# Rework of the start phase: norm factor kept in PSUM, modulation pieces moved to one PSUM region, first weight splits and GEMMs interleaved per k

A Trainium2 kernel in Tile, reviewed for correctness before it was run.

## The reference

~~~python
import jax, jax.numpy as jnp
from jax import lax
import numpy as np
D_MODEL = 1024
BATCH = 1
SEQ = 512
DEPTH = 2
GRID_W = 64
CTX_LEN = 256
A_WIDTH = 512
B_WIDTH = 512
A_CONV = 3
B_CONV = 31
AB_IN = 3 * A_WIDTH + 2 * B_WIDTH
AB_OUT = A_WIDTH + B_WIDTH
N_HEADS = 16
N_KV_HEADS = 4
HEAD_DIM = 64
Q_GROUP = N_HEADS // N_KV_HEADS
Q_W = N_HEADS * HEAD_DIM
KV_W = N_KV_HEADS * HEAD_DIM
WINDOW = 128
BLOCK = 128
ROPE_THETA = 10000.0
D_FF = 2816
FFN_CONV = 3
EPS = 1e-6
NEG_INF = -1e30
N_EVEN = (DEPTH + 1) // 2
N_ODD = DEPTH // 2
kernel_name = 'hybrid_conv_swa_diffusion_block'
def rmsnorm(x, g):
    xf = x.astype(jnp.float32)
    y = xf * lax.rsqrt(jnp.mean(xf * xf, axis=-1, keepdims=True) + EPS)
    return (y * g.astype(jnp.float32)).astype(x.dtype)
def layernorm(x, g, b):
    xf = x.astype(jnp.float32)
    mu = jnp.mean(xf, axis=-1, keepdims=True)
    var = jnp.mean(jnp.square(xf - mu), axis=-1, keepdims=True)
    y = (xf - mu) * lax.rsqrt(var + EPS)
    return (y * g.astype(jnp.float32) + b.astype(jnp.float32)).astype(x.dtype)
def modulate(x, shift, scale):
    return x * (1.0 + scale) + shift
def adaln(cond, w_mod, b_mod):
    m = jax.nn.silu(cond) @ w_mod + b_mod
    return jnp.split(m, 6, axis=-1)
def dwconv(x, w):
    k = w.shape[0]
    return lax.conv_general_dilated(
        x, w[:, None, :], window_strides=(1,), padding=[(k // 2, k // 2)],
        dimension_numbers=('NWC', 'WIO', 'NWC'), feature_group_count=x.shape[-1])
def axial_rope_tables(length):
    rows = length // GRID_W
    row = jnp.repeat(jnp.arange(rows), GRID_W).astype(jnp.float32)
    col = jnp.tile(jnp.arange(GRID_W), rows).astype(jnp.float32)
    n_freq = HEAD_DIM // 4
    inv_freq = ROPE_THETA ** (-jnp.arange(n_freq, dtype=jnp.float32) / n_freq)
    ang = jnp.concatenate([row[:, None] * inv_freq, col[:, None] * inv_freq], axis=-1)
    return jnp.cos(ang)[:, None, :], jnp.sin(ang)[:, None, :]
def apply_rope(x, cos, sin):
    xf = x.astype(jnp.float32)
    x1, x2 = jnp.split(xf, 2, axis=-1)
    return jnp.concatenate([x1 * cos - x2 * sin, x2 * cos + x1 * sin], axis=-1).astype(x.dtype)
def sink_softmax(logits, sink):
    full = jnp.concatenate([logits, jnp.broadcast_to(sink, logits.shape[:-1] + (1,))], axis=-1)
    return jax.nn.softmax(full, axis=-1)[..., :-1]
def conv_mixers(h, w_in, conv_a, conv_b, conv_b_bias, ln_g, ln_b, w_out):
    p = h @ w_in
    g_b, g_c, u_a, v_b, gate_b = jnp.split(
        p, [A_WIDTH, 2 * A_WIDTH, 3 * A_WIDTH, 3 * A_WIDTH + B_WIDTH], axis=-1)
    y_a = g_b * dwconv(g_c * u_a, conv_a)
    u = v_b * jax.nn.sigmoid(gate_b)
    u = dwconv(u, conv_b) + conv_b_bias
    y_b = jax.nn.silu(layernorm(u, ln_g, ln_b))
    return jnp.concatenate([y_a, y_b], axis=-1) @ w_out
def windowed_gqa(h, hc, w_qkv, w_o, sinks, need_ctx_out):
    bsz, length, _ = h.shape
    n_ctx = hc.shape[1]
    scale = HEAD_DIM ** -0.5
    q, k, v = jnp.split(h @ w_qkv, [Q_W, Q_W + KV_W], axis=-1)
    q = q.reshape(bsz, length, N_HEADS, HEAD_DIM)
    k = k.reshape(bsz, length, N_KV_HEADS, HEAD_DIM)
    v = v.reshape(bsz, length, N_KV_HEADS, HEAD_DIM)
    cos, sin = axial_rope_tables(length)
    q = apply_rope(q, cos, sin) * scale
    k = apply_rope(k, cos, sin)
    kc, vc = jnp.split(hc @ w_qkv[:, Q_W:], [KV_W], axis=-1)
    kc = kc.reshape(bsz, n_ctx, N_KV_HEADS, HEAD_DIM)
    vc = vc.reshape(bsz, n_ctx, N_KV_HEADS, HEAD_DIM)
    sink = sinks.astype(jnp.float32).reshape(1, N_KV_HEADS, Q_GROUP, 1, 1)
    nblk = length // BLOCK
    qb = q.reshape(bsz, nblk, BLOCK, N_KV_HEADS, Q_GROUP, HEAD_DIM)
    def band(t):
        tb = t.reshape(bsz, nblk, BLOCK, N_KV_HEADS, HEAD_DIM)
        tp = jnp.pad(tb, ((0, 0), (1, 1), (0, 0), (0, 0), (0, 0)))
        return jnp.concatenate([tp[:, :-2], tp[:, 1:-1], tp[:, 2:]], axis=2)
    k_band, v_band = band(k), band(v)
    blk = jnp.arange(nblk)[:, None, None]
    q_pos = blk * BLOCK + jnp.arange(BLOCK)[None, :, None]
    k_pos = (blk - 1) * BLOCK + jnp.arange(3 * BLOCK)[None, None, :]
    mask = (jnp.abs(q_pos - k_pos) <= WINDOW) & (k_pos >= 0) & (k_pos < length)
    def attend_block(args):
        q_blk, k_blk, v_blk, m = args
        s_loc = jnp.einsum('bqhgd,bshd->bhgqs', q_blk, k_blk).astype(jnp.float32)
        s_loc = jnp.where(m, s_loc, NEG_INF)
        s_ctx = jnp.einsum('bqhgd,bchd->bhgqc', q_blk, kc).astype(jnp.float32)
        p = sink_softmax(jnp.concatenate([s_loc, s_ctx], axis=-1), sink)
        p_loc = p[..., :3 * BLOCK].astype(v_blk.dtype)
        p_ctx = p[..., 3 * BLOCK:].astype(vc.dtype)
        return (jnp.einsum('bhgqs,bshd->bqhgd', p_loc, v_blk)
                + jnp.einsum('bhgqc,bchd->bqhgd', p_ctx, vc))
    out = lax.map(attend_block, (jnp.moveaxis(qb, 1, 0), jnp.moveaxis(k_band, 1, 0),
                                 jnp.moveaxis(v_band, 1, 0), mask))
    y = jnp.moveaxis(out, 0, 1).reshape(bsz, length, Q_W) @ w_o
    yc = None
    if need_ctx_out:
        qc = (hc @ w_qkv[:, :Q_W]).reshape(bsz, n_ctx, N_KV_HEADS, Q_GROUP, HEAD_DIM) * scale
        s = jnp.einsum('bqhgd,bchd->bhgqc', qc, kc).astype(jnp.float32)
        p = sink_softmax(s, sink).astype(vc.dtype)
        yc = jnp.einsum('bhgqc,bchd->bqhgd', p, vc).reshape(bsz, n_ctx, Q_W) @ w_o
    return y, yc
def conv_ffn(h, w_up, conv, w_down):
    u = dwconv(h @ w_up, conv)
    a, g = jnp.split(u, 2, axis=-1)
    return (jax.nn.silu(g) * a) @ w_down
def setup_inputs(seed: int = 0) -> dict:
    key = jax.random.key(seed)
    ks = jax.random.split(key, 22)
    def nrm(k, shape, s):
        return jax.random.normal(k, shape, jnp.float32) * s
    return {
        'x': nrm(ks[0], (BATCH, SEQ, D_MODEL), 1.0),
        'c': nrm(ks[1], (BATCH, D_MODEL), 1.0),
        'ctx': nrm(ks[2], (BATCH, CTX_LEN, D_MODEL), 1.0),
        'c_ctx': nrm(ks[3], (D_MODEL,), 1.0),
        'w_mod': nrm(ks[4], (DEPTH, D_MODEL, 6 * D_MODEL), 0.5 * D_MODEL ** -0.5),
        'b_mod': nrm(ks[5], (DEPTH, 6 * D_MODEL), 0.02),
        'norm_mix': 1.0 + nrm(ks[6], (DEPTH, D_MODEL), 0.02),
        'norm_ffn': 1.0 + nrm(ks[7], (DEPTH, D_MODEL), 0.02),
        'w_in_ab': nrm(ks[8], (N_EVEN, D_MODEL, AB_IN), D_MODEL ** -0.5),
        'conv_a': nrm(ks[9], (N_EVEN, A_CONV, A_WIDTH), A_CONV ** -0.5),
        'conv_b': nrm(ks[10], (N_EVEN, B_CONV, B_WIDTH), B_CONV ** -0.5),
        'conv_b_bias': nrm(ks[11], (N_EVEN, B_WIDTH), 0.02),
        'ln_b_gain': 1.0 + nrm(ks[12], (N_EVEN, B_WIDTH), 0.02),
        'ln_b_bias': nrm(ks[13], (N_EVEN, B_WIDTH), 0.02),
        'w_out_ab': nrm(ks[14], (N_EVEN, AB_OUT, D_MODEL), AB_OUT ** -0.5),
        'w_qkv': nrm(ks[15], (N_ODD, D_MODEL, Q_W + 2 * KV_W), D_MODEL ** -0.5),
        'w_o': nrm(ks[16], (N_ODD, Q_W, D_MODEL), Q_W ** -0.5),
        'sinks': nrm(ks[17], (N_ODD, N_HEADS), 1.0),
        'w_up': nrm(ks[18], (DEPTH, D_MODEL, 2 * D_FF), D_MODEL ** -0.5),
        'w_conv_ffn': nrm(ks[19], (DEPTH, FFN_CONV, 2 * D_FF), FFN_CONV ** -0.5),
        'w_down': nrm(ks[20], (DEPTH, D_FF, D_MODEL), D_FF ** -0.5),
        'final_norm': 1.0 + nrm(ks[21], (D_MODEL,), 0.02),
    }
def reference(x, c, ctx, c_ctx, w_mod, b_mod, norm_mix, norm_ffn, w_in_ab, conv_a, conv_b,
              conv_b_bias, ln_b_gain, ln_b_bias, w_out_ab, w_qkv, w_o, sinks, w_up, w_conv_ffn,
              w_down, final_norm):
    xc = ctx
    for l in range(DEPTH):
        last = l == DEPTH - 1
        sh1, sc1, g1, sh2, sc2, g2 = adaln(c[:, None, :], w_mod[l], b_mod[l])
        csh1, csc1, cg1, csh2, csc2, cg2 = adaln(c_ctx, w_mod[l], b_mod[l])
        h = modulate(rmsnorm(x, norm_mix[l]), sh1, sc1)
        hc = modulate(rmsnorm(xc, norm_mix[l]), csh1, csc1)
        if l % 2 == 0:
            e = l // 2
            y = conv_mixers(h, w_in_ab[e], conv_a[e], conv_b[e], conv_b_bias[e],
                            ln_b_gain[e], ln_b_bias[e], w_out_ab[e])
            yc = None if last else conv_mixers(hc, w_in_ab[e], conv_a[e], conv_b[e], conv_b_bias[e],
                                               ln_b_gain[e], ln_b_bias[e], w_out_ab[e])
        else:
            o = l // 2
            y, yc = windowed_gqa(h, hc, w_qkv[o], w_o[o], sinks[o], not last)
        x = x + g1 * y
        x = x + g2 * conv_ffn(modulate(rmsnorm(x, norm_ffn[l]), sh2, sc2), w_up[l], w_conv_ffn[l], w_down[l])
        if not last:
            xc = xc + cg1 * yc
            xc = xc + cg2 * conv_ffn(modulate(rmsnorm(xc, norm_ffn[l]), csh2, csc2),
                                     w_up[l], w_conv_ffn[l], w_down[l])
    return rmsnorm(x, final_norm)
_drawn_inputs = setup_inputs
def setup_inputs(seed=0):
    import zlib
    import numpy as np
    out = dict(_drawn_inputs(seed))
    spreads = {}
    factors = {'ctx': 23.688,
     'norm_mix': 5.568,
     'norm_ffn': 37.984,
     'conv_b_bias': 64.0,
     'ln_b_gain': 200.0,
     'ln_b_bias': 200.0,
     'sinks': 8.0,
     'final_norm': 20.318,
     'c_ctx': 8.0,
     'w_qkv': 8.0,
     'w_o': 8.0}
    for name, (base, spread) in spreads.items():
        noise = np.random.default_rng([zlib.crc32(name.encode()), seed]).standard_normal(out[name].shape)
        drawn = base * np.exp(spread * noise) if base else spread * noise
        out[name] = __import__('jax').numpy.asarray(drawn.astype(out[name].dtype))
    for name, factor in factors.items():
        out[name] = (out[name] * factor).astype(out[name].dtype)
    return out
~~~

## The kernel before

This version passed the check below.

Parts that the change does not touch are left out, as marked.

~~~python
from collections import deque
from contextlib import ExitStack, contextmanager, nullcontext
from functools import partial
import numpy as np
import concourse.bacc as bacc
import concourse.bass as bass
import concourse.tile as tile
from concourse import mybir
from concourse.bass_utils import run_bass_kernel_spmd
F32 = mybir.dt.float32
BF16 = mybir.dt.bfloat16
F32R = mybir.dt.float32r
I32 = mybir.dt.int32
AF = mybir.ActivationFunctionType
ALU = mybir.AluOpType
PSUM = bass.MemoryType.PSUM
P = 128
DM = 1024
KT = DM // P
SEQ = 512
CTX = 256
GRID_W = 64
C0 = SEQ + 8
T = C0 + CTX
TW = 896
FF = 2816
NF = FF // P
HD = 64
NH = 16
NKV = 4
NB = 4
EPS = 1e-6
NEG = -1e30
SCALE = HD ** -0.5
LAT = (0, SEQ)
CTXS = (C0, T)
HALVES = [(0, SEQ // 2), (SEQ // 2, SEQ)]
CB_TAPS = 31
CB_PAD = 15
CB_W = CB_PAD + SEQ + CB_PAD + CTX + CB_PAD
CB_N = SEQ + CB_PAD + CTX
FEW = 3
DOWNS = {
# ... lines 44 to 46 left out
GROUPS = [list(range(i, j)) for i, j in ((0, 4), (4, 8), (8, 12), (12, 17), (17, 22))]
PARAMS = {}
# ... lines 49 to 55 left out
NPAR = _n
class Kern:
    def __init__(self, tc, a, out):
        self.tc, self.nc, self.a, self.out = tc, tc.nc, a, out
    def run(self):
        with ExitStack() as ctx:
            self.pool = lambda name, bufs=1, **k: ctx.enter_context(self.tc.tile_pool(name=name, bufs=bufs, **k))
# ... lines 63 to 67 left out
            for s in self.slots:
                self.gap(s)
            with self.phase("start") as ph:
                h, sl = self.start(ph)
            with self.phase("mix") as self.ph:
                self.layer0_output(self.layer0_input(h, sl))
            with self.phase("ffn0") as self.ph:
                self.ffn(0, [LAT, CTXS], 6)
            with self.phase("attn") as self.ph:
                heads = self.qkv()
                acts.close()
# ... lines 79 to 86 left out
            self.turn(self.psum(ps, "psd", {"slot": (4, 512)})["slot"] + self.ps["av"] + self.ps["pt"])
            with self.phase("h1") as self.act:
                self.output(o)
                core.close()
                with self.phase("ffn1", "right") as self.ph:
                    self.ffn(1, HALVES, 8)
            ps.close()
    def gap(self, slot):
        self.nc.vector.memset(slot[:, SEQ:C0], 0.0)
    def psum(self, stack, name, tiles):
        pool = stack.enter_context(self.tc.tile_pool(name=name, bufs=1, space=PSUM, reuse_waits="tile"))
        return {t: [pool.tile([P, w], F32, name=f"{t}{i}") for i in range(n)] for t, (n, w) in tiles.items()}
    @contextmanager
    def phase(self, name, side="left"):
        with self.tc.tile_pool(name=name, bufs=1, side=side, reuse_waits="tile") as p:
            yield p
    def setup(self):
        nc, a = self.nc, self.a
        self.cst = self.pool("cst")
        self.wts = self.pool("wts")
        self.tmp = self.pool("tmp", 2)
        self.dram = self.pool("dram", space=bass.MemoryType.DRAM)
        self.par = self.cst.tile([P, NPAR + 64], F32, name="par")[:, :NPAR]
        self.x = [self.cst.tile([P, T], F32, name=f"x{k}") for k in range(KT)]
        for k in range(KT):
            nc.sync.dma_start(self.x[k], a["x"][:, k, :])
        nc.sync.dma_start(self.par, a["par"])
        self.ident = self.cst.tile([P, P], F32, name="ident")
        nc.sync.dma_start(self.ident, a["ident"])
        self.onesm = self.cst.tile([P, P], F32, name="onesm")
        nc.vector.memset(self.onesm, 1.0)
        self.ones2 = self.cst.tile([P, 2], F32, name="ones2")
        nc.vector.memset(self.ones2, 1.0 / DM)
        self.ones2b = self.cst.tile([P, 2], F32, name="ones2b")
        nc.vector.memset(self.ones2b, 2.0 / DM)
        self.mod = self.cst.tile([P, 2, 48, 2], F32, name="mod")
        self.gain = self.cst.tile([P, 4, KT, 2], F32, name="gain")
        self.csil = self.cst.tile([P, KT, 2], F32, name="csil")
# ... lines 125 to 128 left out
    def turn(self, slots):
        self.slots, self.slot_i = slots, 0
    def taken(self):
        s = self.slot()
        i = self.slot_i % len(self.slots)
        return s, (self.slots[i:] + self.slots[:i])[:-1]
    def slot(self):
        s = self.slots[self.slot_i % len(self.slots)]
        self.slot_i += 1
        return s
    def split(self, src, hi, lo):
        self.act_mark = self.nc.scalar.copy(hi, src)
        self.mark = self.nc.vector.tensor_tensor(lo, src, hi.bitcast(F32), op=ALU.subtract)
    def weights(self, dram, n=1024, into=None):
        raw = self.wts.tile([P, 1024], F32, name="wraw", tag="wraw", bufs=3)
        self.nc.sync.dma_start(raw[:, :n], dram)
        hi, lo = into or (self.wts.tile([P, 1024], F32R, name=t, tag=t, bufs=3) for t in ("whi", "wlo"))
        self.split(raw[:, :n], hi[:, :n], lo[:, :n])
        return hi, lo
    def spare(self, i, n=1024, tags=("whi", "wlo")):
        return [self.ph.tile([P, n], F32R, name=t, tag=f"{t}{i}") for t in tags]
    def mm3(self, out, w, k, xh, xl, first, last, more=False):
        hi, lo = (t[:, k * P:(k + 1) * P] for t in w)
        mm = partial(self.nc.tensor.matmul, skip_group_check=more)
        mm(out, lo, xh, start=first, stop=False)
        mm(out, hi, xl, start=False, stop=False)
        self.product = mm(out, hi, xh, start=False, stop=last)
    def gemm(self, out, w, rhs, lo, hi, ks=None, ends=None):
        first, last = ends or (0, len(rhs) - 1)
        for k in range(len(rhs)) if ks is None else ks:
            xh, xl = rhs[k]
            self.mm3(out, w, k, xh[:, lo:hi], xl[:, lo:hi], k == first, k == last)
    def wide_gemm(self, slot, w, rhs, segs, ks=None, ends=None):
        for lo, hi in segs:
            self.gemm(slot[:, lo:hi], w, rhs, lo, hi, ks, ends)
    def places(self, segs):
        wide = self.slots[0].shape[1] > SEQ
        s = [self.slot() for _ in segs[:1 if wide else None]]
        if len(s) < len(segs):
            return [s[0][:, lo:hi] for lo, hi in segs]
        return [t[:, lo % C0:][:, :hi - lo] for t, (lo, hi) in zip(s, segs)]
    def side_by_side(self, slots, rhs, segs, last=None):
        turns = [(seg, slice(None)) for seg in segs]
        if last:
            turns[-1:] = [(segs[-1], slice(last)), (segs[-1], slice(last, None))]
        for seg, some in turns:
            lo, hi = seg
            for k, x in enumerate(rhs):
                xh, xl = (t[:, lo:hi] for t in x)
                for s, w in zip(slots[some], self.pre[some]):
                    wh, wl = (t[:, k * P:(k + 1) * P] for t in w)
                    self.nc.tensor.matmul(s[:, lo:hi], wl, xh, start=k == 0, stop=False)
                    self.nc.tensor.matmul(s[:, lo:hi], wh, xh, start=False, stop=False)
                for s, w in zip(slots[some], self.pre[some]):
                    wh = w[0][:, k * P:(k + 1) * P]
                    self.nc.tensor.matmul(s[:, lo:hi], wh, xl, start=False, stop=k == len(rhs) - 1)
    def mod_piece(self, l, lo, hi, at, dram, acc, tr, room):
        nc = self.nc
        for quarter in range(4):
            if quarter == 2:
                yield
            w = room(quarter)
            nc.sync.dma_start(w, dram[quarter])
            for kk in range(2):
                k = quarter * 2 + kk
                for j in range(4):
                    nc.tensor.matmul(
                        acc[32 * j:32 * j + 2, :], self.csil[:, k, :], w[:, kk, j * P:(j + 1) * P],
                        start=k == 0, stop=k == KT - 1,
                    )
        sb = self.tmp.tile([P, P], F32, name="modsb", tag="r", bufs=1)
        nc.scalar.copy(sb, acc)
        nc.tensor.transpose(tr, sb, self.ident)
        sb = self.tmp.tile([P, P], F32, name="modsb", tag="r", bufs=1)
        nc.scalar.copy(sb, tr)
        nc.vector.tensor_tensor(
            self.mod[:, l, lo:hi, :].rearrange("p (a b) c -> p a b c", a=2)[:, :, at:at + 2, :],
            sb.rearrange("p (a b c) -> p a b c", a=2, b=2)[:, :, :, 0:2],
            self.p("bmod")[:, l * 48 + lo:l * 48 + hi].rearrange("p (a b) -> p a b", a=2)[:, :, at:at + 2]
            .unsqueeze(3).broadcast_to([P, 2, 2, 2]), op=ALU.add)
        yield
    def mod_rows(self, l, j0, n, conds):
        nc = self.nc
        def row(j):
            pool, tag = ((self.ph, "wmod"), (self.tmp, "ss"))[j % 2]
            w = pool.tile([P, DM], F32, name="wmod", tag=tag, bufs=1)
            with self.tc.issue_after(self.mark.ins):
                nc.sync.dma_start(w, self.a["wmt"][l, j])
                for c in range(conds):
                    junk = self.tmp.tile([P, DM], BF16, name="junk", tag="rd", bufs=1)
# ... lines 219 to 224 left out
        self.todo.extend(partial(row, j) for j in range(j0, j0 + n))
        self.todo.append(bias)
    def make_gain(self, n, l, chunk, norm, k0, k1, conds=2):
        g = self.gain[:, n, k0:k1, 0:conds]
# ... lines 229 to 232 left out
    def new_ss(self):
        self.ss = self.tmp.tile([P, DM], F32, name="ss", tag="ss", bufs=1)
    def square_in(self, k, lo, hi, sq=None):
        nc = self.nc
        if k == 0:
            nc.scalar.activation(self.ss[:, lo:hi], self.x[0][:, lo:hi], AF.Square)
            return
        if sq is None:
            sq = self.tmp.tile([P, T], F32, name="sq", tag="tA")[:, :hi - lo]
        nc.scalar.activation(sq, self.x[k][:, lo:hi], AF.Square)
        nc.vector.tensor_tensor(self.ss[:, lo:hi], self.ss[:, lo:hi], sq, op=ALU.add)
    def inverse(self, ss, chunks, ones2, comp, eng):
        nc = self.nc
        n = len(chunks)
        for i, c in enumerate(chunks):
            self.stats = nc.tensor.matmul(comp[:, 2 * i:2 * i + 2], ss[:, c:c + P], ones2, start=True, stop=True)
        v, y, t = (self.tmp.tile([P, 6], F32, name=g, tag=g)[:, :n] for g in ("rv", "ry", "rt"))
        means = comp[:, :2 * n].rearrange("p (n c) -> p n c", c=2)[:, :, 0:1].squeeze(2)
        self.means = nc.scalar.activation(v, means, AF.Copy, bias=EPS)
        eng.tensor_scalar(y.bitcast(I32), v.bitcast(I32), -0.5, float(0x5F3759DF), op0=ALU.mult, op1=ALU.add)
        for _ in range(3):
            eng.tensor_tensor(t, y, y, op=ALU.mult)
            eng.tensor_tensor(t, t, v, op=ALU.mult)
            eng.tensor_scalar(t, t, -0.5, 1.5, op0=ALU.mult, op1=ALU.add)
            eng.tensor_tensor(y, t, y, op=ALU.mult)
        return y
    def rstd(self, ss, segs, ones2, slot, eng=None, pool=None, project=None):
        nc = self.nc
        chunks = [c for lo, hi in segs for c in range(lo, hi, P)]
        n = len(chunks)
        o = slot
        off = segs[0][0] - segs[0][0] % C0
        y = self.inverse(ss, chunks, ones2, o[:, segs[0][0] - off:segs[0][0] - off + 2 * n], eng or nc.gpsimd)
        d = (pool or self.tmp).tile([P, n, P], F32, name="rd", tag="rd", bufs=1)
        nc.vector.tensor_tensor(
            d, self.ident.unsqueeze(1).broadcast_to([P, n, P]), y.unsqueeze(2).broadcast_to([P, n, P]), op=ALU.mult
        )
        if project:
            with self.tc.issue_after(self.stats.ins):
                next(project)
        i = 0
        with self.tc.issue_after(self.product.ins) if project else nullcontext():
            for lo, hi in segs:
                m = (hi - lo) // P
                nc.tensor.matmul(
                    o[:, lo - off:hi - off], self.onesm, d[:, i:i + m, :].rearrange("p n c -> p (n c)"), start=True, stop=True)
                i += m
        return o[:, segs[0][0] - off:segs[-1][1] - off]
    def new_h(self, n=TW):
        return [tuple(self.act.tile([P, n], F32R, name="h", tag=f"h{c}{k}") for c in "hl") for k in range(KT)]
    def mod_in(self, h, k, r, n, l, shift, segs, raw=None):
        nc = self.nc
        lo, hi = segs[0][0], segs[-1][1]
        xr = self.tmp.tile([P, T], F32, name="xr", tag="tB")
        nc.vector.tensor_tensor(xr[:, lo:hi], self.x[k][:, lo:hi], r, op=ALU.mult)
        t = self.tmp.tile([P, T], F32, name="ht", tag="tC") if raw is None else raw(k, lo)
# ... lines 289 to 298 left out
        if k < 2:
            nc.vector.tensor_tensor(h[k][1][:, lo:hi], t[:, lo:hi], h[k][0][:, lo:hi].bitcast(F32), op=ALU.subtract)
        else:
            self.split(t[:, lo:hi], h[k][0][:, lo:hi], h[k][1][:, lo:hi])
    def modulated(self, h, r, n, l, shift, seg, raw=None):
        for k in range(KT):
            self.mod_in(h, k, r, n, l, shift, [seg], raw)
# ... lines 306 to 311 left out
    def conv3(self, acc, u, w, n):
        nc = self.nc
        nc.scalar.activation(acc[:, :n], u[:, :n], AF.Copy, scale=w[:, 1:2])
        for o, i, j in ((slice(1, n), slice(0, n - 1), 0), (slice(0, n - 1), slice(1, n), 2)):
            nc.vector.scalar_tensor_tensor(acc[:, o], u[:, i], w[:, j:j + 1], acc[:, o], op0=ALU.mult, op1=ALU.add)
    def project(self, w, n, rhs, segs, l, chunk, ms=range(KT), lead=0, late=0, few=(), room={}):
        def close(m, acc, seg):
            self.gate_in(m, acc, l, chunk, *seg)
            self.square_in(m, *seg)
        nl = len(rhs)
        led = [(m, self.weights(w[m], n), self.places(segs)) for m in ms[:lead]]
        for ks in (range(nl - 1), range(nl - 1, nl)):
            for _, ww, accs in led:
# ... lines 325 to 329 left out
        held = []
        for i, m in enumerate(ms[lead:]):
            if not late and i in few:
                yield
            ww = self.weights(w[m], n, room[m]() if m in room else None)
            now = segs
            if m in ms[len(ms) - late:]:
                held.append((m, ww))
                now = segs[:1]
            for acc, seg in zip(self.places(now), now):
                self.gemm(acc, ww, rhs, *seg)
                close(m, acc, seg)
        last = self.product
        for i, (m, ww) in enumerate(held):
            if i in few:
                yield
            with self.tc.issue_after(last.ins):
                acc, = self.places(segs[1:])
                self.gemm(acc, ww, rhs, *segs[1])
                close(m, acc, segs[1])
        yield
    def start(self, ph):
        nc, a = self.nc, self.a
        segs = [LAT, CTXS]
        self.new_ss()
        for k in range(KT):
            self.square_in(k, 0, T)
        sl = [self.slot() for _ in range(3)]
        ms = self.slot()
        nc.vector.memset(ms[:, 0:P], 0.0)
        def piece(q):
            room = lambda _: ph.tile([P, 2, 512], F32, name="wmod", tag="wmod", bufs=14)
            for _ in self.mod_piece(0, 0, 16, 2 * q, a["wm0"][q], ms[:, 0:P], ms[:, 768:768 + P], room):
                pass
            self.make_gain(0, 0, 1, self.p("nmix")[:, 0:8], 2 * q, 2 * q + 2)
        piece(0)
        rp = self.rstd(self.ss, segs, self.ones2, sl[0], eng=nc.vector, pool=ph)
        r = self.tmp.tile([P, T], F32, name="r", tag="ss", bufs=1)
        nc.scalar.copy(r, rp)
        room = [[ph.tile([P, DM], F32R, name=t) for t in ("whi0", "wlo0")], None, None]
        first = [self.weights(a["w_in"][m], into=room[m]) for m in range(3)]
        piece(1)
        h = self.new_h()
        for q in range(4):
            for k in (2 * q, 2 * q + 1):
                self.mod_in(h, k, r, 0, 0, 0, segs)
            for k in (2 * q, 2 * q + 1):
                for s, w in zip(sl, first):
                    self.wide_gemm(s, w, h, segs, [k])
            if q == 0:
                piece(2)
                piece(3)
        return h, sl
    def layer0_input(self, h, sl):
        a = self.a
        segs = [LAT, CTXS]
        self.cacc, self.taps, self.last, y = [None] * 4, [], None, [None] * 8
        self.glu(0, sl[0], sl[1])
        self.ahead = self.weights(a["w_in"][3])
        sl.append(self.tile_in(3, h, segs))
        self.glu(1, sl[2], sl[3])
        for j in (2, 3):
            self.glu(j, *[self.tile_in(m, h, segs) for m in (2 * j, 2 * j + 1)])
        gates = self.gates()
# ... lines 394 to 398 left out
    def gates(self):
        def room(quarter):
            return self.ph.tile([P, 2, 512], F32, name="wmod", tag=("whi0", "wlo0")[quarter % 2])
        for i in range(6):
            slot = self.slot()
            yield from self.mod_piece(
                0, 16 + 4 * i, 20 + 4 * i, 0, self.a["wm1"][i], slot[:, 0:P], slot[:, 768:768 + P], room)
    def layer0_output(self, y):
        w, segs = self.a["w_out"], [LAT, CTXS]
        half = slice(0, 4 * P)
        def place(m):
            return [self.act.tile([P, 4 * P], F32R, name="wo", tag=f"h{c}{m}") for c in "hl"]
        first = [self.weights(w[m][:, half], 4 * P) for m in range(3)]
        with self.tc.issue_after(self.tapped.ins):
            first += [self.weights(w[m][:, half], 4 * P, place(m)) for m in range(3, KT)]
        slots = [self.slot() for _ in range(4)]
        self.turn(slots[1:])
        for s, ww in zip(self.slots[:2], first):
            self.wide_gemm(s, ww, y, segs, range(3), (0, 3))
        self.conv_norm(slots[0], y)
        with self.tc.issue_after(self.mean.ins):
            self.wide_gemm(self.slots[2], first[2], y, segs, range(3), (0, 3))
        for m in range(KT):
            with self.tc.issue_after(self.added.ins if m else self.centred.ins):
                s = self.slot()
                self.wide_gemm(s, first[m], y, segs, range(3 if m < 3 else 0, 4), (0, 3))
                for seg in segs:
                    self.gate_in(m, s[:, seg[0]:seg[1]], 0, 2, *seg)
        self.new_ss()
        self.gap(slots[0])
        self.slots = self.slots + slots[:1]
        room = {m: partial(place, m) for m in range(KT)}
        up = self.a["w_up"][0]
        project = self.project([w[m][:, 4 * P:] for m in range(KT)], 4 * P, y[4:], segs, 0, 2, late=KT, few=(2, 5), room=room)
        self.tokens_in_turn(segs, project, (1, 0, 3), [up[0, 0], up[0, 1], up[1, 0]], 3)
    def tokens_in_turn(self, segs, project, norm, first, early=1, room=(), raw=None):
        self.pre = [self.weights(w) for w in first[:early]]
        next(project)
        self.h = self.new_h(-(-segs[-1][1] // P) * P)
        r = self.spread(segs[0], project)
        next(project)
        rest = first[early:]
        room = [None] * (len(rest) - len(room)) + list(room)
        self.pre += [self.weights(w, into=i) for w, i in zip(rest, room)]
        self.modulated(self.h, r, *norm, segs[0], raw)
        self.marks = self.mark, self.act_mark
        self.modulated(self.h, self.spread(segs[1]), *norm, segs[1], raw)
    def spread(self, seg, project=None):
        r = self.tmp.tile([P, SEQ], F32, name="r", tag="r", bufs=1)[:, :seg[1] - seg[0]]
        s, others = self.taken()
        self.turn(others)
        self.nc.scalar.copy(r, self.rstd(self.ss, [seg], self.ones2, s, project=project))
        i = self.slot_i % len(others)
        self.turn(others[i:] + others[:i] + [s])
        return r
    def tap(self, n):
        for _ in range(n):
            left = [j for j, t in enumerate(self.taps) if t]
            if not left:
                return
            other = [j for j in left if j != self.last] or left
            self.last = min(other, key=lambda j: (j // 2, -len(self.taps[j])))
            self.taps[self.last].popleft()()
# ... lines 462 to 464 left out
    def tile_in(self, m, h, segs):
        w = self.ahead
        if m < 19:
            self.ahead = self.weights(self.a["w_in"][m + 1])
        s = self.slot()
        self.wide_gemm(s, w, h, segs)
        self.tap(9)
        return s
    def glu(self, j, v, g):
        nc = self.nc
        sg = self.tmp.tile([P, T], F32, name="sg", tag="tB")
        sigmoid = nc.scalar.activation(sg, g[:, :T], AF.Sigmoid)
        if j == 3:
            with self.tc.issue_after(sigmoid.ins):
                nc.scalar.activation(self.tmp.tile([P, 1], F32, name="z", tag="z", bufs=4), self.ones2[:, 0:1], AF.Silu)
        ub = self.ph.tile([P, TW], F32, name="ub", tag=f"gh{4 + j}")[:, :CB_W]
        for lo, n in ((0, CB_PAD), (CB_PAD + SEQ, CB_PAD), (CB_W - CB_PAD, CB_PAD)):
            nc.gpsimd.memset(ub[:, lo:lo + n], 0.0)
        for dst, (lo, hi) in ((CB_PAD, LAT), (2 * CB_PAD + SEQ, CTXS)):
            nc.vector.tensor_tensor(ub[:, dst:dst + hi - lo], v[:, lo:hi], sg[:, lo:hi], op=ALU.mult)
        w = self.p("convb").rearrange("p (j k) -> p j k", k=CB_TAPS)[:, j, :]
        acc = self.ph.tile([P, TW], F32, name="cacc", tag=f"gl{4 + j}")[:, :CB_N]
        self.cacc[j] = acc
        nc.scalar.activation(acc, ub[:, :CB_N], AF.Identity, scale=w[:, 0:1], bias=self.p("convbb")[:, j:j + 1])
        def tap(t):
            self.tapped = nc.vector.scalar_tensor_tensor(
                acc, ub[:, t:t + CB_N], w[:, t:t + 1], acc, op0=ALU.mult, op1=ALU.add)
        self.taps.append(deque(partial(tap, t) for t in range(1, CB_TAPS)))
        if j == 1:
            self.cs = self.ph.tile([P, TW], F32, name="cs", tag="cs")[:, :CB_N]
            self.taps[1].append(lambda: nc.gpsimd.tensor_tensor(self.cs, self.cacc[0], acc, op=ALU.add))
    def conva(self, j, h, segs, gates):
        nc = self.nc
        w = self.p("conva").rearrange("p (j k) -> p j k", k=3)[:, j, :]
        s = []
        for m in range(3):
            s.append(self.tile_in(8 + 3 * j + m, h, segs))
            if m == 0:
                gc = self.tmp.tile([P, T], F32, name="gc", tag="tB")
                nc.scalar.copy(gc, s[0][:, :T])
            next(gates)
        z = self.tmp.tile([P, T], F32, name="z", tag="tA")
        nc.vector.tensor_tensor(z, s[1][:, :T], gc, op=ALU.mult)
        acc = self.tmp.tile([P, T], F32, name="acca", tag="tC")
        self.conv3(acc, z, w, T)
        ya = self.tmp.tile([P, T], F32, name="ya", tag="tB")
        nc.vector.tensor_tensor(ya, s[2][:, :T], acc, op=ALU.mult)
        return self.pair(j, ya, T, T)
    def pair(self, j, src, n, width):
        gh = self.ph.tile([P, -(-width // P) * P], F32R, name="gh", tag=f"gh{j}")
        gl = self.ph.tile([P, -(-width // P) * P], F32R, name="gl", tag=f"gl{j}")
        self.split(src[:, :n], gh[:, :n], gl[:, :n])
        return gh, gl
    def conv_norm(self, slot, out):
        nc = self.nc
        segs = [LAT, (SEQ + CB_PAD, CB_N)]
        ones = self.ph.tile([P, P], F32, name="ones")
        nc.vector.memset(ones, 2.0 / DM)
        self.new_ss()
        rs = [self.tmp.tile([P, SEQ], F32, name="r", tag="r", bufs=1), self.ph.tile([P, CTX], F32, name="r")]
        for i, (lo, hi) in enumerate(segs):
            n = hi - lo
            at = slot[:, i * SEQ:][:, :n]
            for j, acc in enumerate((self.cs, *self.cacc[2:])):
                mean = nc.tensor.matmul(at, ones, acc[:, lo:hi], start=j == 0, stop=j == 2)
            ss = self.ss[:, lo - lo % SEQ:][:, :n]
            for j, acc in enumerate(self.cacc):
                centred = nc.vector.tensor_tensor(acc[:, lo:hi], acc[:, lo:hi], at, op=ALU.subtract)
                if j == 0:
                    nc.scalar.activation(ss, acc[:, lo:hi], AF.Square)
                else:
                    sq = self.ph.tile([P, SEQ], F32, name="sqb", tag=("whi0", "wlo0")[j % 2])[:, :n]
                    nc.scalar.activation(sq, acc[:, lo:hi], AF.Square)
                    added = nc.vector.tensor_tensor(ss, ss, sq, op=ALU.add)
            if i == 0:
                self.mean, self.centred, self.added = mean, centred, added
            nc.scalar.copy(rs[i], self.rstd(ss, [(0, n)], self.ones2b, at))
        def finish(j, i):
            (lo, hi), (d0, d1) = segs[i], (LAT, CTXS)[i]
            if i == 0:
                out[4 + j] = tuple(
                    self.ph.tile([P, TW], F32R, name=t, tag=tag)
                    for t, tag in (("gh", f"gh{4 + j}"), ("gl", ("gl8", "cs", "whi0", "wlo0")[j])))
            d = self.tmp.tile([P, SEQ], F32, name="dn", tag="tB")[:, :hi - lo]
            nc.vector.tensor_tensor(d, self.cacc[j][:, lo:hi], rs[i], op=ALU.mult)
            sb = self.tmp.tile([P, SEQ], F32, name="sb", tag="tC")[:, :hi - lo]
            nc.scalar.activation(sb, d, AF.Silu, scale=self.p("lng")[:, j:j + 1], bias=self.p("lnb")[:, j:j + 1])
            self.split(sb, *(t[:, d0:d1] for t in out[4 + j]))
        for i in range(2):
            for j in range(4):
                finish(j, i)
    def weight_sums(self):
        dma = self.nc.gpsimd.dma_start
        w = self.a["w_up"][1]
        add = dict(accum_op=ALU.add)
        self.sums = {}
        def pair(f):
            a11, a21, a12, a22 = (w[f, i, :, j:j + 512] for i, j in ((0, 0), (0, 512), (1, 0), (1, 512)))
            s1, s3 = (self.dram.tile([P, 512], F32, name=t, tag=f"{t}_{f}") for t in ("s1", "s3"))
            s24 = self.dram.tile([P, 1024], F32, name="s24", tag=f"s24_{f}")
# ... lines 565 to 575 left out
        todo = deque(range(FEW, NF))
        while todo or under:
            while todo and len(under) < 8:
                under.append(pair(todo.popleft()))
            for _ in range(len(under)):
                p = under.popleft()
                if next(p, p) is not p:
                    under.append(p)
                    yield
    def tick(self, src, n):
        t = self.nc.gpsimd.tensor_copy(self.tmp.tile([P, P], F32, name="tk", tag="tk", bufs=1)[:, 0:1], src[:, 0:1])
        with self.tc.issue_after(t.ins):
            for _ in range(n):
                next(self.summing, None)
    def load_seven(self, f):
        w = self.a["w_up"][1][f]
        s1, s24, s3 = self.sums[f]
        for parts in ((w[0][:, :512], s1), (s24,), (s3, w[1][:, :512]), (w[1][:, 512:],)):
            raw, n = self.wts.tile([P, 1024], F32, name="wraw", tag="wraw", bufs=3), 0
            for p in parts:
                self.nc.sync.dma_start(raw[:, n:n + p.shape[1]], p)
                n += p.shape[1]
            yield raw[:, :n]
    def next_seven(self, raws, out, first=False):
        for i, raw in enumerate(raws):
            if i == 0 and first:
                for j in range(2):
                    hi, lo = (self.ph.tile([P, SEQ], F32R, name=t, tag=f"{t}{4 + j}") for t in ("gh", "gl"))
                    self.split(raw[:, 512 * j:512 * j + 512], hi, lo)
                    out.append((hi, lo))
            else:
                if i == 3:
                    hi, lo = (self.act.tile([P, DM], F32R, name=f"{t}2") for t in ("whi", "wlo"))
                else:
                    hi, lo = (self.wts.tile([P, 1024], F32R, name=t, tag=t, bufs=3) for t in ("whi", "wlo"))
# ... lines 611 to 614 left out
    def seven(self, f, parts, h, then, early, late):
        nc = self.nc
        xa, va, ya = (self.slot()[:, :256] for _ in range(3))
        ua, ug = (self.ph.tile([P, SEQ], F32, name=n, tag=f"{n}{f % 2}") for n in ("ua", "ug"))
        q = lambda t, i: t[:, 256 * i:256 * i + 256]
        b = {n: [(q(x[0], i), q(x[1], i)) for x in src] for n, src, i in (
            ("11", h[0::2], 0), ("21", h[1::2], 0), ("22", h[1::2], 1),
            *((n, list(zip(self.th, self.tl)), i) for i, n in enumerate(("n1", "t3", "n2", "t4"))))}
        lo, hi = slice(0, 256), slice(256, 512)
        def product(acc, w, n, start=False):
            for k in range(4):
                self.mm3(acc, w, k, *b[n][k], start and k == 0, k == 3, not start)
        a11, s1, s2, s4, s3, a12, a22 = parts
        product(xa, a11, "11", True)
        nc.scalar.copy(ua[:, lo], xa)
        product(va, s1, "n1", True)
        nc.scalar.activation(ug[:, hi], va, AF.Copy, scale=-1.0)
        then()
        early()
        product(xa, s2, "n2")
        nc.scalar.copy(ua[:, hi], xa)
        product(va, s4, "22")
        nc.vector.tensor_tensor(ua[:, hi], ua[:, hi], va, op=ALU.add)
        then()
        product(ya, a12, "21", True)
        nc.vector.tensor_tensor(ua[:, lo], ua[:, lo], ya, op=ALU.add)
        product(xa, s3, "t3")
        nc.vector.tensor_tensor(ug[:, hi], ug[:, hi], xa, op=ALU.subtract)
        then()
        late()
        product(xa, a22, "t4")
        nc.scalar.activation(ug[:, lo], xa, AF.Copy, scale=-1.0)
        then()
        return ua, ug
    def late_room(self, i):
        return [self.act.tile([P, DM], F32R, name=f"{t}{i}") for t in ("whi", "wlo")]
    def quarter_room(self, p):
        return [self.shifted(pool, t, p, F32R) for t, pool in (("th", self.act), ("tl", self.ph))]
    def shifted(self, pool, name, p, dtype):
        i, n = ((8, 1032), (0, 1024), (0, 1024), (0, 1144))[p]
        return pool.tile([P, n], dtype, name=name, tag=f"{name}{p}")[:, i:i + 1024]
    def ffn(self, l, segs, ng):
# ... lines 657 to 662 left out
        if l == 0:
            self.cb = self.ph.tile([P, 2, DM], F32, name="cb")
            nc.sync.dma_start(self.cb, a["cc_row"].partition_broadcast(P))
            def silu():
                with self.tc.issue_after(self.act_mark.ins):
                    nc.scalar.activation(self.cb, self.cb, AF.Silu)
            self.todo.append(silu)
# ... lines 670 to 692 left out
        def up(f):
# ... lines 694 to 705 left out
            for part in range(2):
# ... lines 707 to 718 left out
                t = self.tmp.tile([P, T], F32, name="cf", tag=("tA", "tB")[part])
# ... lines 720 to 723 left out
            sg = self.tmp.tile([P, T], F32, name="sgf", tag="tC")
# ... lines 725 to 748 left out
        def cb():
            t = self.ph.tile([P, 2, DM], F32R, name="wcb", tag="cb")
# ... lines 751 to 772 left out
    def rope(self, s, tab):
        nc = self.nc
        q, t, y = (self.tmp.tile([P, T], F32, name="rp", tag=g)[:, :SEQ] for g in ("tA", "tB", "tC"))
# ... lines 776 to 783 left out
    def qkv(self):
# ... lines 785 to 787 left out
        tab = self.ph.tile([P, 2, SEQ], F32, name="tab")
        nc.sync.dma_start(tab, a["rope"])
        sink = self.ph.tile([P, P], F32, name="sink")[:, :NH]
        nc.sync.dma_start(sink, a["sinks"].partition_broadcast(P))
        nsink = self.ph.tile([P, P], F32, name="nsink")[:, :NH]
        nc.vector.tensor_scalar(nsink, sink, -1.0, None, op0=ALU.mult)
        wq = [self.pre[2], self.weights(a["w_q"][1], into=[
            self.ph.tile([P, DM], F32R, name="wq", tag=f"qs{i}") for i in (KT - 2, KT - 1)])]
# ... lines 796 to 798 left out
        for i, s in enumerate(sl):
            y = self.rope(s[:, :SEQ], tab)
            for j in range(2):
                hi, lo = (self.ph.tile([P, SEQ + CTX], F32R, name=f"k{c}{2 * i + j}") for c in "hl")
# ... lines 803 to 810 left out
        for i in range(KT):
            s = self.slot()
            self.gemm(s[:, :SEQ], wq[i] if i < 2 else self.weights(a["w_q"][i]), h, *LAT)
            pair = self.ph.tile([P, 2, SEQ], F32R, name="qs", tag=f"qs{i}")
# ... lines 815 to 821 left out
        with self.tc.issue_after(self.copied.ins):
            nc.scalar.activation(self.tmp.tile([P, 1], F32, name="z", tag="z", bufs=4), self.onesm[:, 0:1], AF.Exp)
# ... lines 824 to 826 left out
        mask = self.tmp.tile([P, 512], F32, name="mask", tag="rd", bufs=1)
        nc.sync.dma_start(mask, a["mask"][:, P:])
        for b in range(6):
# ... lines 830 to 837 left out
            t = self.ph.tile([P, NKV, HD], F32, name=f"v{b}")
# ... lines 839 to 842 left out
    def attention(self, qs, kk, vs, nsink, ps):
        nc, a = self.nc, self.a
        mask = self.core.tile([P, 640], F32, name="mask")
        nc.sync.dma_start(mask, a["mask"])
        o = [tuple(self.core.tile([P, SEQ], F32R, name=f"o{c}{k}") for c in "hl") for k in range(KT)]
# ... lines 848 to 857 left out
        def project(m, ks=range(KT)):
# ... lines 859 to 863 left out
            if ks[-1] == KT - 1:
                self.gate_in(m, s, 1, 2, *HALVES[0])
                self.square_in(m, *HALVES[0], self.tmp.tile([P, 256], F32, name="sq", tag="rd", bufs=1))
# ... lines 867 to 891 left out
    def scores(self, i, b, kv, g, qs, kk, mask, nsink, s):
# ... lines 893 to 902 left out
        if i % 10 < 6:
            sm = self.tmp.tile([P, T], F32, name="sm", tag=("tA", "tB", "tC")[i % 10 % 3])
        else:
            sm = self.core.tile([P, 768], F32, name="sm", tag=f"sm{i % 10}")
        nm, z = (self.tmp.tile([P, w], F32, name=t, tag=t, bufs=4)[:, :1] for t, w in (("nm", 32), ("z", 1)))
# ... lines 908 to 914 left out
    def transposed(self, i, ps):
# ... lines 916 to 920 left out
        t = pool.tile([P, 512], F32, name="pt", tag=tag, bufs=1)
# ... lines 922 to 929 left out
    def output(self, o):
        a = self.a
        w = a["w_up"][1]
        room = [[self.act.tile([P, DM], F32R, name=f"{t}{i}") for t in ("whi", "wlo")] for i in range(3)]
# ... lines 934 to 942 left out
    def quarters(self):
        nc = self.nc
        self.th, self.tl = [], []
        for p, raw in enumerate(self.raw):
            b = raw.rearrange("p (q n) -> p q n", q=4)
            t, u = (self.tmp.tile([P, T], F32, name="qs", tag=g)[:, :SEQ] for g in ("tA", "tB"))
# ... lines 949 to 969 left out
    def final(self, seg, slots, y, both=True):
        nc = self.nc
        for i, s in enumerate(slots):
            half, c = divmod(i, 2)
            tag, bufs = (("tC", 2), ("tC", 2), ("r", 1), ("rd", 1))[i] if both else (("tA", "tB")[c], 2)
            o = self.tmp.tile([P, 512], F32, name="fo", tag=tag, bufs=bufs)
# ... lines 976 to 981 left out
def _rope_tables():
    rows = SEQ // GRID_W
    row = np.repeat(np.arange(rows), GRID_W).astype(np.float32)
    col = np.tile(np.arange(GRID_W), rows).astype(np.float32)
# ... lines 986 to 990 left out
    return np.ascontiguousarray(np.tile(t, (2, 1, 1)))
# ... lines 992 to 1048 left out
def kernel(**inputs):
    arrays = _pack({n: np.asarray(v) for n, v in inputs.items()})
    nc = bacc.Bacc("TRN2", target_bir_lowering=False, num_devices=1, dynamic_dma_scratch_size=1024)
    a = {
        n: nc.dram_tensor(f"in_{n}", v.shape, mybir.dt.from_np(v.dtype), kind="ExternalInput").ap()
# ... lines 1054 to 1056 left out
    out = nc.dram_tensor("out_x", (SEQ, DM), F32, kind="ExternalOutput").ap()
# ... lines 1058 to 1063 left out
~~~

## The change

The change shortens the opening of layer 0. The normalisation factor `r` is read straight from PSUM rather than copied to SBUF. The modulation pieces accumulate and transpose in the unused last 128 columns of the same slot. The hi/lo split of the first three `w_in` tiles is spread over ScalarE, VectorE and GpSimd. Each k-slice's GEMMs are issued right after that slice is modulated, with pieces 1 to 3 placed between slices, so TensorE starts sooner.

~~~diff
--- before.py
+++ after.py
@@ -137,9 +137,11 @@
         self.slot_i += 1
         return s
     def split(self, src, hi, lo):
         self.act_mark = self.nc.scalar.copy(hi, src)
-        self.mark = self.nc.vector.tensor_tensor(lo, src, hi.bitcast(F32), op=ALU.subtract)
+        self.low(src, hi, lo)
+    def low(self, src, hi, lo, eng=None):
+        self.mark = (eng or self.nc.vector).tensor_tensor(lo, src, hi.bitcast(F32), op=ALU.subtract)
     def weights(self, dram, n=1024, into=None):
         raw = self.wts.tile([P, 1024], F32, name="wraw", tag="wraw", bufs=3)
         self.nc.sync.dma_start(raw[:, :n], dram)
         hi, lo = into or (self.wts.tile([P, 1024], F32R, name=t, tag=t, bufs=3) for t in ("whi", "wlo"))
@@ -197,9 +199,9 @@
                         start=k == 0, stop=k == KT - 1,
                     )
         sb = self.tmp.tile([P, P], F32, name="modsb", tag="r", bufs=1)
         nc.scalar.copy(sb, acc)
-        nc.tensor.transpose(tr, sb, self.ident)
+        self.mod_turned = nc.tensor.transpose(tr, sb, self.ident)
         sb = self.tmp.tile([P, P], F32, name="modsb", tag="r", bufs=1)
         nc.scalar.copy(sb, tr)
         nc.vector.tensor_tensor(
             self.mod[:, l, lo:hi, :].rearrange("p (a b) c -> p a b c", a=2)[:, :, at:at + 2, :],
@@ -255,9 +257,9 @@
             eng.tensor_tensor(t, t, v, op=ALU.mult)
             eng.tensor_scalar(t, t, -0.5, 1.5, op0=ALU.mult, op1=ALU.add)
             eng.tensor_tensor(y, t, y, op=ALU.mult)
         return y
-    def rstd(self, ss, segs, ones2, slot, eng=None, pool=None, project=None):
+    def rstd(self, ss, segs, ones2, slot, eng=None, pool=None, project=None, after=None):
         nc = self.nc
         chunks = [c for lo, hi in segs for c in range(lo, hi, P)]
         n = len(chunks)
         o = slot
@@ -270,9 +272,11 @@
         if project:
             with self.tc.issue_after(self.stats.ins):
                 next(project)
         i = 0
-        with self.tc.issue_after(self.product.ins) if project else nullcontext():
+        if project:
+            after = self.product
+        with self.tc.issue_after(after.ins) if after else nullcontext():
             for lo, hi in segs:
                 m = (hi - lo) // P
                 nc.tensor.matmul(
                     o[:, lo - off:hi - off], self.onesm, d[:, i:i + m, :].rearrange("p n c -> p (n c)"), start=True, stop=True)
@@ -355,31 +359,36 @@
         for k in range(KT):
             self.square_in(k, 0, T)
         sl = [self.slot() for _ in range(3)]
         ms = self.slot()
-        nc.vector.memset(ms[:, 0:P], 0.0)
+        nc.vector.memset(ms[:, 896:1024], 0.0)
         def piece(q):
             room = lambda _: ph.tile([P, 2, 512], F32, name="wmod", tag="wmod", bufs=14)
-            for _ in self.mod_piece(0, 0, 16, 2 * q, a["wm0"][q], ms[:, 0:P], ms[:, 768:768 + P], room):
+            for _ in self.mod_piece(0, 0, 16, 2 * q, a["wm0"][q], ms[:, 896:1024], ms[:, 896:1024], room):
                 pass
             self.make_gain(0, 0, 1, self.p("nmix")[:, 0:8], 2 * q, 2 * q + 2)
         piece(0)
-        rp = self.rstd(self.ss, segs, self.ones2, sl[0], eng=nc.vector, pool=ph)
-        r = self.tmp.tile([P, T], F32, name="r", tag="ss", bufs=1)
-        nc.scalar.copy(r, rp)
-        room = [[ph.tile([P, DM], F32R, name=t) for t in ("whi0", "wlo0")], None, None]
-        first = [self.weights(a["w_in"][m], into=room[m]) for m in range(3)]
-        piece(1)
+        r = self.rstd(self.ss, segs, self.ones2, ms, eng=nc.vector, pool=ph, after=self.mod_turned)
+        first, raws = [], []
+        for m in range(3):
+            raws.append(self.wts.tile([P, 1024], F32, name="wraw", tag="wraw", bufs=3))
+            nc.sync.dma_start(raws[m], a["w_in"][m])
+            first.append([ph.tile([P, DM], F32R, name=t) for t in ("whi0", "wlo0")] if m == 0 else
+                         [self.wts.tile([P, 1024], F32R, name=t, tag=t, bufs=3) for t in ("whi", "wlo")])
+            nc.scalar.copy(first[m][0], raws[m])
+        self.low(raws[0], *first[0])
+        self.low(raws[2], *first[2], nc.gpsimd)
         h = self.new_h()
         for q in range(4):
             for k in (2 * q, 2 * q + 1):
+                if k == 1:
+                    self.low(raws[1], *first[1])
+                    piece(1)
                 self.mod_in(h, k, r, 0, 0, 0, segs)
-            for k in (2 * q, 2 * q + 1):
                 for s, w in zip(sl, first):
                     self.wide_gemm(s, w, h, segs, [k])
-            if q == 0:
-                piece(2)
-                piece(3)
+            if q < 2:
+                piece(q + 2)
         return h, sl
     def layer0_input(self, h, sl):
         a = self.a
         segs = [LAT, CTXS]
~~~

## The check

The check is the build for the chip, then a run in the instruction-level simulator with its race detector on. The run must end, and the outputs must be finite and agree with the reference within bounds. The ways it can end:

A. it passes
B. a data race: two accesses to the same memory (SBUF, PSUM or DRAM) that nothing orders, a PSUM bank conflict among them
C. a semaphore race: a wait that different increments can meet, or an increment or clear that is not ordered with a wait and can change what the wait sees
D. deadlock or hang: instructions wait on each other for ever, whether the build finds the cycle, the simulator stops, or the run times out
E. NaN or inf turns up in an output or on the way
F. wrong values: finite, but they differ from the reference by more than the check allows
G. a read of memory that was never written or still holds another tile's data, or an access out of bounds
H. the build refuses the kernel: no space, an operand or instruction that the hardware rules do not allow, or a check of the builder such as low-precision accumulation
I. the chip stops the program with an error

## The review, before the run

**PSUM slot `ms`.**
- `rstd` now writes statistics to columns 0:12 (n = 6 chunks). It then writes the broadcast to 0:512 and 520:776.
- Columns 512:520 are zeroed by `gap`, so the DVE read of `r` over 0:776 touches only written data.
- The pieces use 896:1024, which is disjoint from `r`. It fits only if the slot is 1024 wide. The allocation is not shown, but two banks per slot and four slots make exactly eight banks.

**Written-bits.**
- `r`'s context half and the piece accumulator share bank 1 of `ms`. By the Trainium skill's PSUM page, a start matmul clears bits over the whole bank in the quadrants it writes, but not data.
- The danger is the broadcast landing inside an open piece accumulation. `after=self.mod_turned` puts it behind piece 0's transpose.
- Pieces 1 to 3 are traced later, and Tile orders same-bank accesses within a tensor. Their start flags leave `r`'s data intact.

**Bank collisions.** DVE reads `r` across both banks while TensorE and ScalarE use bank 1 for the pieces. Tile serialises same-bank pairs of one tile, so this costs time rather than correctness.

**Accumulator and transpose in one region.**
- `scalar.copy(sb, acc)` precedes the transpose, and the second copy precedes the next piece.
- Rows other than 32j and 32j+1 start at zero from the memset. Later they hold finite transposed values. Only columns 32j and 32j+1 of the result are used, so this is safe.

**SBUF slots.**
- Three `wraw` tiles fit bufs=3, and two `whi`/`wlo` tiles fit bufs=3.
- Sixteen `wmod` tiles rotate over 14 buffers, and piece 0's are released early.
- `r` no longer takes the `ss` tag. No space or slot cycle arises from these.

**GpSimd split.** `self.low(raws[2], *first[2], nc.gpsimd)` has only SBUF operands. The F32R output on that engine is a small builder risk.

**Order of the weight splits against their readers (least trusted).**
- After the DMAs and the three ScalarE copies, the code calls `self.low(raws[0], *first[0])` and `self.low(raws[2], *first[2], nc.gpsimd)`. The lo half of `first[1]` is left for later, under `if k == 1: self.low(raws[1], *first[1])`.
- The change also deletes the second `for k in (2 * q, 2 * q + 1):`. The loop `for s, w in zip(sl, first): self.wide_gemm(s, w, h, segs, [k])` therefore runs inside the first k loop.
- Trip q=0, k=0: the `k == 1` branch is skipped, `mod_in(h, 0, ...)` runs, then three `wide_gemm` calls follow with ks=[0].
- The second call passes `w = first[1]`. `mm3` takes `lo = first[1][1][:, 0:128]` and issues `mm(out, lo, xh, start=first, stop=False)` as its first matmul, for LAT and then for CTXS.
- No instruction traced so far has written that `wlo` tile. Its only writer is `low(raws[1], ...)`, traced on the next trip.
- Tile derives dependencies from trace order. The matmul has no producer to wait for, and the later subtract becomes a write-after-read behind it. No reordering can rescue the k=0 product.
- In the old two-loop form, a split at k == 1 would still have preceded every GEMM. Issuing the GEMMs per k removed that protection.

**How it shows.**
- A tile gets its slot at its first write, so this read comes before the tile owns memory. The likely report is a read of unwritten or unallocated bytes.
- If the build lets it through, the `wlo` buffer has had no earlier tenant that wrote this data, so it would still hold the simulator's NaN fill. A scheduler that makes the read wait for the allocation while the write waits for the read would report a deadlock instead.
- Correct output would need the lo term at k=0 to be present, and it is not.

Chances: A 3%, B 3%, C 1%, D 12%, E 14%, F 4%, G 55%, H 7%, I 1%.

Forecast: G.

## The result

The version read memory that it had not written, or went out of bounds.

~~~text
RuntimeError: Attempt to read data for sbuf tensor wlo_219 (id: 45) accessed memory that's uninitialized
~~~

## The repair

A later version passed the same check. Against the failing version:

~~~diff
--- before.py
+++ after.py
@@ -374,22 +374,24 @@
             nc.sync.dma_start(raws[m], a["w_in"][m])
             first.append([ph.tile([P, DM], F32R, name=t) for t in ("whi0", "wlo0")] if m == 0 else
                          [self.wts.tile([P, 1024], F32R, name=t, tag=t, bufs=3) for t in ("whi", "wlo")])
             nc.scalar.copy(first[m][0], raws[m])
         self.low(raws[0], *first[0])
         self.low(raws[2], *first[2], nc.gpsimd)
         h = self.new_h()
         for q in range(4):
             for k in (2 * q, 2 * q + 1):
+                self.mod_in(h, k, r, 0, 0, 0, segs)
+                if k == 0:
+                    with self.tc.issue_after(self.mark.ins):
+                        self.low(raws[1], *first[1])
                 if k == 1:
-                    self.low(raws[1], *first[1])
                     piece(1)
-                self.mod_in(h, k, r, 0, 0, 0, segs)
                 for s, w in zip(sl, first):
                     self.wide_gemm(s, w, h, segs, [k])
             if q < 2:
                 piece(q + 2)
         return h, sl
     def layer0_input(self, h, sl):
         a = self.a
         segs = [LAT, CTXS]
         self.cacc, self.taps, self.last, y = [None] * 4, [], None, [None] * 8
~~~

## Why

The fault lies in where the lo half of the second weight tile is written. The `for m in range(3)` loop writes all three hi halves with `nc.scalar.copy(first[m][0], raws[m])`. Two lo halves follow at once: `self.low(raws[0], *first[0])` and `self.low(raws[2], *first[2], nc.gpsimd)`. The third, `self.low(raws[1], *first[1])`, stands under `if k == 1:`.

The same change removed the second `for k in (2 * q, 2 * q + 1):`, so the GEMMs now run inside the first k loop. On trip q = 0, k = 0, the code order is:

1. The branch `if k == 1:` is skipped.
2. `self.mod_in(h, 0, r, ...)` writes h[0].
3. `self.wide_gemm(s, w, h, segs, [k])` runs for the three pairs of `zip(sl, first)`.

In the second pair, `w` is `first[1]`. `mm3` slices both halves at `k * P:(k + 1) * P`, which is columns 0 to 127. Its first matmul is `mm(out, lo, xh, start=first, stop=False)`, so the unwritten half is read straight away, once for LAT and once for CTXS.

The only writer of that tile is traced one trip later. Ordering follows trace order, so the matmul has no producer of that operand to wait for. The later subtract can only be ordered behind the read.

The message names `wlo_219`. Of the tiles in `first`, the m = 0 lo tile is named `wlo0`, and the m = 2 lo tile is written by GpSimd before the loop. The lo tiles made by `weights` are written by `split` before they are returned. The other makers of `wlo` tiles, `spare` and `next_seven`, are untouched by the change and belonged to a version that passed. By elimination the tile is `first[1][1]`. The suffix 219 was not counted out, and the message does not name the reading instruction.

In the version before the change, `weights` called `split`, which wrote both halves before returning, so no GEMM could come first.

In the repair, the lines that remove the fault are `if k == 0:` and the moved `self.low(raws[1], *first[1])`, now above the `wide_gemm` loop of the same trip. The write now precedes every read in trace order, so the matmul waits for it. This is a cure: the k = 0 product gets its true lo operand.

Two other parts of the repair are not needed for it:

- Moving `mod_in` above the branch. For k = 1 it needs gain 1, which piece 0 already made (`2 * q, 2 * q + 2` with q = 0). `piece(1)` still comes before k = 2.
- `with self.tc.issue_after(self.mark.ins):`. It only shapes issue order. In the lines shown, the last setter of `self.mark` is the GpSimd subtract, while the new subtract is on VectorE. Lines left out of `mod_in` may set it again, so what this edge does is not settled.

A smaller repair would put `self.low(raws[1], *first[1])` beside the other two `low` calls before the loop (not run).

The evidence does not settle how the build gave a slot to a tile that is read before its first write. It shows only that the build did not stop there and that the simulator found the bytes uninitialised.

## On a chip

By the code it would do harm: the k = 0 lo product in `sl[1]` would use whatever bytes lay in SBUF. The Trainium skill's PSUM page says a matmul without the start flag adds where the written bit is set, as the first matmul leaves it here, so the wrong term would stay in the sum. What those bytes would hold, and so the size of the error, is not shown (not run on a chip).

## The review in hindsight

The review named the fault and its letter. The deciding step was tracing the first trip with real numbers: "Trip q=0, k=0: the `k == 1` branch is skipped", then following `first[1]` into `mm3` to its first matmul and asking who had written that operand.

It also tied together two edits that look harmless apart. A lo write guarded by `k == 1` precedes every GEMM in the two-loop form, and the merged loop takes that away.

It left deadlock at 12% because the tile is read before the first write that would give it a slot. The run shows the build got past that point.

## What to carry to other kernels

When a helper that wrote two buffers together is split so that one write can be deferred, list the first reader of each buffer and check that the write stands above it in trace order. Recheck every guard on a loop index when two loops are merged, because a guard such as `k == 1` may have been safe only while the readers sat in a later loop. An ordering derived from trace order cannot mend a read traced before its only write; it turns that write into a successor of the read.
